# A change to a kernel

A Trainium2 kernel in raw Bass. Each change is traced through the code before it is run; then its result is given, and at the end why.

## The inputs

From the reference program:

~~~python
D_MODEL = 2048
BATCH = 1
SEQ = 128
DEPTH = 2
DEC_BATCH = 1
DEC_SEQ = 128
PAST_LEN = 128
GRID_W = 64
N_MIXERS = 2
N_HEADS = 16
HEAD_DIM = D_MODEL // N_HEADS
NA_ROWS_MAX = 8
NA_COLS = 16
RPB_R = 2 * NA_ROWS_MAX - 1
RPB_C = 2 * NA_COLS - 1
S5_CH = 16
S5_GROUPS = D_MODEL // S5_CH
S5_P = 64
Q_BLOCK = 128
EPS = 1e-6
DT_MIN = 0.001
DT_MAX = 0.1
kernel_name = "hybrid_na_s5_prefix_denoise_step"
_drawn_inputs = setup_inputs
def setup_inputs(seed: int = 0) -> dict:
    key = jax.random.key(seed)
    ks = jax.random.split(key, 32)
    f32 = jnp.float32
    d = D_MODEL
    sd = d ** -0.5
    def nrm(k, shape, s=1.0):
        return jax.random.normal(k, shape, f32) * s
    n_idx = jnp.arange(S5_P, dtype=f32)
    return {
        "x_prompt": nrm(ks[0], (BATCH, SEQ, d)),
        "x_sample": nrm(ks[1], (DEC_BATCH, DEC_SEQ, d)),
        "cache_l0_k": nrm(ks[2], (DEC_BATCH, PAST_LEN, N_HEADS, HEAD_DIM)),
        "cache_l0_v": nrm(ks[3], (DEC_BATCH, PAST_LEN, N_HEADS, HEAD_DIM)),
        "state_l1_s5": nrm(ks[4], (DEC_BATCH, 2, 2, S5_GROUPS, S5_P), 0.5),
        "c": nrm(ks[5], (DEC_BATCH, d)),
        "c_ctx": nrm(ks[6], (d,)),
        "l0_norm_g": 1.0 + nrm(ks[7], (d,), 0.1),
        "l0_w_ada": nrm(ks[8], (d, 3 * d), 0.5 * sd),
        "l0_b_ada": nrm(ks[9], (3 * d,), 0.01),
        "l0_w_in": nrm(ks[10], (d, 4 * d), sd),
        "l0_rpb": nrm(ks[11], (N_HEADS, RPB_R, RPB_C), 0.1),
        "l0_w_out": nrm(ks[12], (d, d), sd),
        "l1_norm_g": 1.0 + nrm(ks[13], (d,), 0.1),
        "l1_w_ada": nrm(ks[14], (d, 3 * d), 0.5 * sd),
        "l1_b_ada": nrm(ks[15], (3 * d,), 0.01),
        "l1_w_in": nrm(ks[16], (d, 2 * d), sd),
        "l1_a_re": -0.5 + nrm(ks[17], (2, S5_GROUPS, S5_P), 0.01),
        "l1_a_im": jnp.pi * n_idx + nrm(ks[18], (2, S5_GROUPS, S5_P), 0.01),
        "l1_log_dt": jax.random.uniform(ks[19], (2, S5_GROUPS), f32,
                                        minval=math.log(DT_MIN), maxval=math.log(DT_MAX)),
        "l1_b_re": nrm(ks[20], (2, S5_GROUPS, S5_P, S5_CH), (2.0 * S5_CH) ** -0.5),
        "l1_b_im": nrm(ks[21], (2, S5_GROUPS, S5_P, S5_CH), (2.0 * S5_CH) ** -0.5),
        "l1_c_re": nrm(ks[22], (2, S5_GROUPS, S5_CH, S5_P), (2.0 * S5_P) ** -0.5),
        "l1_c_im": nrm(ks[23], (2, S5_GROUPS, S5_CH, S5_P), (2.0 * S5_P) ** -0.5),
        "l1_d": nrm(ks[24], (d,)),
        "l1_w_glu": nrm(ks[25], (d, d), sd),
        "l1_b_glu": nrm(ks[26], (d,), 0.01),
        "l1_w_out": nrm(ks[27], (d, d), sd),
        "final_norm_g": 1.0 + nrm(ks[28], (d,), 0.1),
    }
def setup_inputs(seed=0):
    import zlib
    import numpy as np
    out = dict(_drawn_inputs(seed))
    spreads = {}
    factors = {'cache_l0_k': 2.937,
     'l0_b_ada': 4.257,
     'l0_rpb': 64.0,
     'l1_b_ada': 3.047,
     'l1_a_re': 20.615,
     'l1_b_glu': 64.0,
     'l1_c_re': 3.219,
     'l1_c_im': 3.234}
    for name, (base, spread) in spreads.items():
        noise = np.random.default_rng([zlib.crc32(name.encode()), seed]).standard_normal(out[name].shape)
        drawn = base * np.exp(spread * noise) if base else spread * noise
        out[name] = __import__('jax').numpy.asarray(drawn.astype(out[name].dtype))
    for name, factor in factors.items():
        out[name] = (out[name] * factor).astype(out[name].dtype)
    return out
~~~

## The kernel

This version passes the check below. Parts that the changes do not touch are left out, as marked.

~~~python
import math
from contextlib import ExitStack
import concourse.bass as bass
from concourse import mybir
import numpy as np
F32 = mybir.dt.float32
F32R = mybir.dt.float32r
ALU = mybir.AluOpType
ACT = mybir.ActivationFunctionType
AX = mybir.AxisListType.X
P = 128
D = 2048
KT = D // P
NS = 2
BN = 512
CK = 4
NCK = KT // CK
# ... lines 18 to 21 left out
GRID_W, NA_COLS, NA_ROWS = 64, 16, 8
NEG = -1e30
S5G, S5P, S5C = 128, 64, 16
CH = 4
NCH = P // CH
M2 = NS * NCH
NW = 4
NR = 16
GW = 2 * NR
NDL = 2 * CH - 1
NQ = 4 * NW
GQ = 2 * NR // 4
B_IN0, B_OUT0, B_IN1, B_GLU, B_OUT1, B_END = 0, 16, 20, 28, 32, 36
A_EARLY = 8
UB = 2 * NCK
NU = B_END * UB
AHEAD = 3
TG = KT // 2
STAGES = (B_IN0, B_OUT0, B_IN1, B_GLU, B_OUT1)
def table_units(n):
    if n < 12:
        steps = ((1, 3, 4, 7, 8), (11, 14, 15, 17, 18), (18, 21, 22, 27, 28))[n % 3] if n else (4, 6, 7, 9, 10)
        return tuple(UB * 4 * (n // 3) + u for u in steps)
    steps = ((2, 5, 6, 8, 9), (9, 11, 12, 14, 15), (16, 18, 19, 21, 22), (23, 25, 26, 28, 29))[n - 12]
# ... lines 46 to 49 left out
def ada_beside(b):
    if 0 <= b < 12:
        return 8 + b
# ... lines 53 to 74 stand in the diff
    return sum(1 + is_gate(ada_beside(x)) for x in range(b) if ada_beside(x) is not None)
def fin_bank(b):
    return 4 if b == B_IN1 else 7
def ada_order(b):
    return sum(ada_beside(x) is not None for x in range(b))
def build(nc, d):
    with ExitStack() as ctx:
        K = 1024
        def at(name, shape, off, dt=F32):
            return nc.alloc_sbuf_tensor_at(name, shape, dt, offset=16512 + off)
        def sem(name):
            return ctx.enter_context(nc.semaphore(name))
# ... lines 87 to 90 left out
        xhi = at("xhi", [P, KT, NS, P], 80 * K, F32R)
# ... lines 92 to 100 stand in the diff
        bT = at("bT", [P, 24, 4], m + 6 * K + 64)
# ... lines 102 to 110 left out
        ar = 176 * K
# ... lines 112 to 126 left out
        par = at("par", [P, 4, GQ, S5C], 62 * K)
        bs = at("bs", [P, 2, 4, P], m + 2 * K)
        apw = at("apw", [P, 2, CH + 1, S5G], ar + 20 * K + 256)
# ... lines 130 to 132 left out
        pw = at("pw", [P, 2, 2, CH, GQ], ar + 30 * K + 768)
        dm = at("dm", [P, 4, 2, S5C], ar + 31 * K + 256)
        tmp = at("tmp", [P, 18, S5G], 128 * K)
# ... lines 136 to 154 stand in the diff
        ps = ctx.enter_context(nc.psum_tensor("ps", [P, 8, BN], F32))
        band_d = nc.dram_tensor("band_scratch", (NW, 4, 4, 2, S5C, NDL * S5C), F32).ap()
        bt_d = nc.dram_tensor("btab_scratch", (NW, P, NR * 2 * P), F32).ap()
        ct_d = nc.dram_tensor("ctab_scratch", (NW, P, 4, 2 * CH * GQ * S5C), F32).ap()
        u_d = nc.dram_tensor("u_scratch", (NS * P, D), F32).ap()
# ... lines 160 to 166 stand in the diff
        s_ada0, s_ada1 = sem("ada_early_used"), sem("ada_used")
        s_cz, s_cond, s_adasb = sem("cond_zero"), sem("cond_ready"), sem("ada_sb")
        s_adaE, s_adaEout = sem("ada_early_fin"), sem("ada_early_out")
        s_adafin, s_adaout, s_bg = sem("ada_fin"), sem("ada_out"), sem("bgate_in")
# ... lines 171 to 177 stand in the diff
        s_ctout, s_dm, s_f = sem("c_stored"), sem("skip_in"), sem("s5_factors")
        s_band, s_bandsb, s_bandd, s_bandout = sem("band_pe"), sem("band_sb"), sem("band_d"), sem("band_stored")
        s_attin, s_kvout = sem("att_in"), sem("kv_out")
        s_qT, s_qTsb, s_kT, s_kTsb = sem("qT_pe"), sem("qT_sb"), sem("kT_pe"), sem("kT_sb")
# ... lines 182 to 185 left out
        s_u2, s_u2p = sem("u2_in"), sem("u2_ordered")
        s_uT, s_uTsb = sem("uT_pe"), sem("uT_sb")
        s_bt = [sem(f"btab_in{i}") for i in range(4)]
        s_kept, s_back = sem("x_gate_kept"), sem("x_gate_back")
        s_hyf, s_factors = sem("hy_forward"), sem("scan_factors")
        s_ct = [sem(f"ctab_in{i}") for i in range(2)]
        s_kd, s_h0, s_tact = sem("kd_in"), sem("h0_in"), sem("t_affine_act")
        s_S, s_Ssb = sem("S_pe"), sem("S_sb")
        s_scan, s_hy, s_y, s_ysb = sem("scan"), sem("hy"), sem("y_pe"), sem("y_sb")
        s_yout, s_yin = sem("y_stored"), [sem(f"y_in{i}") for i in range(NW)]
        s_yz = sem("y_times_z")
# ... lines 197 to 218 left out
        def _(sp):
# ... lines 220 to 226 left out
            def b_table_quarter(n):
# ... lines 228 to 232 left out
                if n >= 4:
                    sp.wait_ge(s_S, n - 3)
                sp.dma_start(btab[:, n % 4].rearrange("p r i c -> p (r i c)"),
                             bt_d[n // 4, :, n % 4 * 4 * 2 * P:(n % 4 + 1) * 4 * 2 * P]).then_inc(s_bt[n % 4], 16)
# ... lines 237 to 245 stand in the diff
                else:
                    sp.wait_ge(s_wused, 2 * (g - 3))
                sp.dma_start(raw[:, g % 4], d["w"][b, :, c]).then_inc(s_raw[g % 4], 16)
                b, half = (g // NCK - 1, 1) if g % NCK == 1 else (g // NCK, 0)
# ... lines 250 to 261 left out
        def _(pool):
            seq = chain(pool, s_pool)
            for name, dst in (("ldt", tmp[:, 0]), ("are", tmp[:, 1]), ("aim", tmp[:, 2])):
                pool.dma_start(dst, d[name]).then_inc(s_pole, 16)
            for st in range(NS):
                pool.dma_start(WA[:, st], d["x"][st]).then_inc(s_x, 16)
            pool.dma_start(dm[:], d["dm"][0]).then_inc(s_dm, 16)
# ... lines 269 to 284 stand in the diff
                    store_bands(w - 1)
                    pool.dma_start(dm[:], d["dm"][w]).then_inc(s_dm, 16)
                pool.wait_ge(s_bbm, n + 1)
                if n >= 1:
                    pool.wait_ge(s_band, n)
# ... lines 290 to 295 stand in the diff
                    if j == 0:
# ... lines 297 to 299 left out
                pool.wait_ge(s_ctm, 2 * (n + 1))
# ... lines 301 to 307 stand in the diff
                    for e in range(2):
                        p0 = 32 * j + 16 * e
                        pool.dma_start(band_d[w, :, j, e].rearrange("q c k -> c q k"),
                                       bands[p0:p0 + 16, :, e].rearrange("p q k c -> p q (k c)")).then_inc(s_bandout, 16)
# ... lines 312 to 318 stand in the diff
                for name, dst in (("bias", bias_b), ("kcT", kc_b), ("vc", vc_b)):
                    pool.dma_start(dst[:], d[name][hb]).then_inc(s_attin, 16)
# ... lines 321 to 366 left out
            def c_table_quarter(n):
                if n >= 2:
                    pool.wait_ge(s_y, n - 1)
                pool.dma_start(ctab[:, n % 2].rearrange("p i t g c -> p (i t g c)"), ct_d[n // 4, :, n % 4]).then_inc(s_ct[n % 2], 16)
            def local_table(w):
                if w >= 1:
                    pool.wait_ge(s_y, 4 * w)
                for e in range(2):
                    for s in range(CH):
                        p0 = e * CH * S5C + s * S5C
                        k0 = (CH - 1 - s) * S5C
                        pool.dma_start(kd[p0:p0 + S5C],
                                       band_d[w, :, :, e].rearrange("q j c k -> c (q j) k")[:, :, k0:k0 + 64]).then_inc(s_kd, 16)
            def store_u(w):
                wait_evacuated(pool, B_IN1 + w)
                for st in range(NS):
                    pool.dma_start(u_d[st * P:(st + 1) * P, w * BN:(w + 1) * BN], ub[w % 2][:, st]).then_inc(s_ubout[w % 2], 16)
                pool.wait_ge(s_ubout[w % 2], 32 * (w // 2 + 1))
            def load_u(w):
# ... lines 386 to 398 stand in the diff
                store_u(w)
                load_u(w)
                if w == 1:
# ... lines 402 to 427 stand in the diff
                               fso[:, ri].rearrange("g (d p) -> g d p", d=2)).then_inc(s_stout, 16)
# ... lines 429 to 431 left out
        def _(pe):
            mm = nc.tensor.matmul
            tr = nc.tensor.transpose
# ... lines 435 to 497 left out
            def transposed(i, g):
                n = TG * i + g
                src = (WA, WA, WA, Y, WA)[i]
                if i in (0, 2):
                    pe.wait_ge(s_xn, 4 * (i // 2) + g // 2 + 1)
                if i == 3:
                    pe.wait_ge(s_yin[g // 2], 16)
                if g >= AHEAD:
                    pe.wait_ge(s_xlo, n - AHEAD + 1)
                for k in range(2):
                    for st in range(NS):
# ... lines 509 to 516 stand in the diff
                    wait_evacuated(pe, b - 2)
                pe.wait_ge(s_lo, k0 + 1)
                s = k0 % 4
                for k in range(2):
                    kt = 2 * u + k
                    for st in range(NS):
                        acc = ps[:, 2 * (b % 2) + st]
                        mm(acc, xhi[:, kt, st], whi[:, s, k], start=kt == 0, stop=False)
                        mm(acc, xhi[:, kt, st], wlo[:, k0 // 2 % 4, k0 % 2, k], start=False, stop=False)
                        last = mm(acc, xlo[:, kt, st], whi[:, s, k], start=False, stop=kt == KT - 1)
                last.then_inc(s_wused, 1)
# ... lines 528 to 532 left out
            def attention(hb, b, u):
# ... lines 534 to 576 left out
            def modulation(b, u):
# ... lines 578 to 595 left out
                if a1 is not None and u % 4 == 3:
                    for c in (u // 2 - 1, u // 2):
                        if c == 0:
                            pe.wait_ge(s_adasb, A_EARLY + ada_order(b))
# ... lines 600 to 616 stand in the diff
                    pe.wait_ge(s_uTsb, 2 * (w + 1))
                pe.wait_ge(s_bt[q], 16 * (w + 1))
                if n >= 1:
                    pe.wait_ge(s_Ssb, 4 * n)
                for ri in range(2):
                    for k in range(4):
                        for e in range(2):
                            h = slice(e * M2, (e + 1) * M2)
                            c0 = (4 * ri + k) * M2
                            last = mm(ps[:, (4, 7)[e], c0:c0 + M2], btab[h, q, k, ri],
# ... lines 627 to 642 stand in the diff
                    for e in range(2):
                        h = slice(e * M2, (e + 1) * M2)
                        mm(out[k][e], utf[h, w, 4 * q + k], kd[h, 4 * q + k], start=k == 0, stop=False)
                for k in range(4):
# ... lines 647 to 692 stand in the diff
            act.wait_ge(s_const, 16 * 6)
            act.wait_ge(s_cz, 1)
            af(cT32[:, :, 0:NS], condT[:], ACT.Silu).then_inc(s_cond, 1)
# ... lines 696 to 723 left out
            def tables(k):
                for n in range(NQ):
                    units = table_units(n)
                    for half in range(2):
                        if k == units[1] + half:
                            if n >= 1:
                                act.wait_ge(s_bsout[half], 16 * n)
                            act.wait_ge(s_btT, 2 * n + half + 1)
                            af(bs[:, half].rearrange("p x c -> p (x c)"), ps[:, 5 + half], ACT.Copy).then_inc(s_bs, 1)
                            c0 = (n % 4 * 2 + half) * BN
                            act.wait_ge(s_bs, 2 * n + half + 1)
                            act.dma_start(bt_d[n // 4, :, c0:c0 + BN], bs[:, half].rearrange("p x c -> p (x c)")).then_inc(s_bsout[half], 16)
                    if k == units[3]:
                        if n >= 4 and n % 4 == 0:
                            act.wait_ge(s_bandout, 128 * (n // 4))
                        act.wait_ge(s_band, n + 1)
                        bank = ps[:, 5]
                        af(bands[:, n % 4, :, CH - 1:NDL], bank[:, 0:P].rearrange("p (e k c) -> p e k c", e=2, c=S5C), ACT.Copy)
                        af(bands[:, n % 4, :, 0:CH - 1], bank[:, P:2 * P].rearrange("p (e k c) -> p e k c", e=2, c=S5C)[
                            :, :, 0:CH - 1], ACT.Copy).then_inc(s_bandsb, 1)
# ... lines 744 to 816 left out
            def s5_ordered(w):
                act.wait_ge(s_u2, 64 * (w + 1))
                if w >= 1:
                    act.wait_ge(s_uT, 2 * w)
                for e in range(2):
                    dst = u2p[:].rearrange("p v (e t c) -> p v e t c", e=2, t=CH)[:, :, e]
                    af(dst, u2[:, :, e].rearrange("p t (v c) -> p v t c", c=S5C), ACT.Copy).then_inc(s_u2p, 1)
# ... lines 824 to 830 stand in the diff
                if n == 0:
                    act.wait_ge(s_kept, 32)
                    act.wait_ge(s_xn, 8)
# ... lines 834 to 888 stand in the diff
                    if ada_order(b) > 2:
                        act.wait_ge(s_adafin, fins(b - 1))
                    af(adasb[:, a % 2], ps[:, 4], ACT.Copy).then_inc(s_adasb, 1)
                if 0 <= b < B_OUT0:
                    attention(b // 4, b % 4, u)
                tables(k)
# ... lines 895 to 901 stand in the diff
                        w = b - B_IN1
# ... lines 903 to 909 left out
                    if B_IN1 + NW <= b < B_GLU:
                        c0 = (b - B_IN1 - NW) * BN
# ... lines 912 to 920 left out
                    if B_GLU <= b < B_OUT1:
                        for st in range(NS):
                            n = NS * (b - B_GLU) + st
                            act.wait_ge(s_evV, NS * (B_IN1 - B_OUT0) + n + 1)
# ... lines 925 to 933 stand in the diff
        def _(dve):
# ... lines 935 to 982 left out
            seq(tt(t0, t2, aim, ALU.mult))
            seq(tt(f_im, f_im, t0, ALU.subtract))
            tt(ff[:, 1], f_im, den, ALU.mult).then_inc(s_f, 1)
# ... lines 986 to 993 stand in the diff
                bre, bim = par[:, 0], par[:, 1]
                m2g = m2[:, 0:GQ * S5C].rearrange("p (g c) -> p g c", c=S5C)
                fre, fim = [ff[:, i, n * GQ:(n + 1) * GQ].unsqueeze(2).to_broadcast([P, GQ, S5C]) for i in range(2)]
# ... lines 997 to 1007 left out
                for ri in range(2):
                    out = bt[:, ri].rearrange("p g k -> p (g k)")
                    times(out, pw[:, 0, 0], bb[:, ri])
                    seq(times(m2[:], pw[:, 0, 1], bb[:, 1 - ri]))
# ... lines 1012 to 1017 stand in the diff
                def times(dst, power, v):
                    return tt(dst.rearrange("p (t g c) -> p t g c", t=CH, c=S5C),
# ... lines 1020 to 1038 left out
            def tables(k):
                for n in range(NQ):
                    units = table_units(n)
                    if k == units[0]:
                        b_table(n)
                    if k == units[2]:
                        c_table(n)
                    if k == units[4]:
                        add_diagonals(n)
# ... lines 1048 to 1121 left out
            def modulation(b, u):
                a0 = ada_beside(b - 1)
                if a0 is None or not (u == 3 or u == 5 and is_gate(a0)):
                    return
                part = (u - 3) // 2
                dve.wait_ge(s_adafin, fins(b - 1) + part + 1)
                i = a0 % 4
                if is_gate(a0):
                    dve.wait_ge(s_bg, 16 * (4 * (a0 // 12) + i + 1))
                    if a0 >= 12:
                        wait_evacuated(dve, b - 1)
                    tt(gate[:, part, i * BN:(i + 1) * BN], ps[:, fin_bank(b)], bgate[:], ALU.add).then_inc(s_adaout, 1)
                else:
                    val = ps[:, fin_bank(b), 0:4 * NS].rearrange("p (k s) -> p k s", s=NS)
                    scale = a0 % 12 >= 4
                    shift_or_scale((None, val) if scale else (val, None), a0 // 12, a0 - 4 * scale, 4 * i, 4, s_adaout)
            def residual(b, lay, buf):
                c0 = b % 4 * BN
# ... lines 1140 to 1143 left out
                for st in range(NS):
                    last = tt(X[:, st, c0:c0 + BN], X[:, st, c0:c0 + BN], buf[:, st], ALU.add)
# ... lines 1146 to 1214 stand in the diff
                    cols = slice(w * BN, (w + 1) * BN)
                    tt(WA[:, :, cols], WA[:, :, cols], Y[:, :, cols], ALU.mult).then_inc(s_yz, 1)
                    dve.wait_ge(s_yz, w + 1)
# ... lines 1218 to 1220 left out
                if u == UB - 1:
# ... lines 1222 to 1225 left out
                    if b == B_IN1 - 1:
# ... lines 1227 to 1233 stand in the diff
                            if n >= 2:
                                dve.wait_ge(s_gsig, n - 1)
                            tt(tg[:, st], ps[:, 2 * (b % 2) + st], bglu[:, c0:c0 + BN], ALU.add).then_inc(s_evV, 1)
                        for st in range(NS):
# ... lines 1238 to 1240 left out
                            tt(g_, g_, tg[:, 2 + st], ALU.mult).then_inc(s_g, 1)
                    if b == B_OUT1:
# ... lines 1243 to 1250 stand in the diff
                        for g in range(AHEAD):
# ... lines 1252 to 1299 left out
    c0 = np.clip(q % GRID_W - NA_COLS // 2, 0, GRID_W - NA_COLS)
# ... lines 1301 to 1309 left out
    st = i["state_l1_s5"][0].reshape(2, 2, NW, 2, NR, S5P)
    h0 = np.zeros((2, S5P, NW, 2, NR, 2, NS), f)
    h0[..., 1] = st.transpose(0, 5, 2, 1, 4, 3)
# ... lines 1313 to 1328 left out
~~~

## The check

Each version is built for the chip and then run in the instruction-level simulator with its race detector on. The run must end, and the outputs must be finite and agree with the reference within bounds. A version can fail by a data race, a semaphore race, a deadlock, NaN or inf, wrong values, a read of memory that it has not written, or a refusal by the build. The simulator fills memory that was never written with NaN and refuses most reads of bytes that still belong to an earlier tile.

## Change 1, to the kernel above

~~~diff
--- before.py
+++ after.py
@@ -53,22 +53,34 @@
     if B_OUT0 <= b < B_OUT0 + 4:
         return 20 + b - B_OUT0
     return None
-U_AT = tuple(UB * (B_IN1 + 1 + w) + 4 for w in range(NW))
-S_AT = tuple(x + 2 for x in U_AT[:2]) + (UB * 24 + 4, UB * 25 + 4)
-SCAN_AT = (S_AT[0] + 4, S_AT[1] + 4, S_AT[2] + 4, S_AT[3] + 4)
+B_PAIR = B_GLU
+ORDER_AT = tuple(UB * (B_IN1 + 1 + w) + 4 for w in range(NW))
+U_AT = tuple(x + 2 for x in ORDER_AT)
+S_AT = tuple(x + 2 for x in U_AT[:2]) + (198, 206)
+SCAN_AT = tuple(x + 4 for x in S_AT)
 TICKS = 2
-LAG = TICKS * (SCAN_AT[1] - SCAN_AT[0])
-SLOT = 2 * 2 * GW * NCH
 HY_AT = tuple(x + NCH // TICKS for x in SCAN_AT)
-Y_AT = tuple(x + 1 for x in HY_AT)
+Y_AT = tuple(x + 2 for x in HY_AT)
+X_AT = {226: 3, 230: 4, 231: 5, 234: 6, 235: 7}
+YZ_AT = (230, 231, 234, 236)
+BT_FROM = 84
+def place(k):
+    j = k - UB * B_PAIR
+    if 0 <= j < 2 * UB:
+        return B_PAIR + j // 2 % 2, 2 * (j // 4) + j % 2
+    return k // UB, k % UB
 def s5_at(starts, n, k):
     return next(((w, k - x) for w, x in enumerate(starts) if 0 <= k - x < n), None)
 def quarters_at(starts, k):
-    return [(w, q) for w, x in enumerate(starts) for q in range(4) if x + (q // 2 if w == NW - 1 else q) == k]
-def ahead(b, u):
-    if b != B_GLU:
-        return (u + AHEAD,) if u + AHEAD < TG else ()
-    return {0: (3,), 1: (4,), 2: (5,), 5: (6,), 6: (7,)}.get(u, ())
+    last = (0, 0, 2, 2) if starts is HY_AT else (0, 0, 1, 1)
+    return [(w, q) for w, x in enumerate(starts) for q in range(4) if x + (last[q] if w == NW - 1 else q) == k]
+def ahead(k):
+    b, u = k // UB, k % UB
+    if b in (B_PAIR, B_PAIR + 1):
+        return (X_AT[k],) if k in X_AT else ()
+    return (u + AHEAD,) if b in STAGES and u + AHEAD < TG else ()
+def stage(k):
+    return max(i for i, b in enumerate(STAGES) if UB * b <= k)
 def is_gate(a):
     return a % 12 >= 8
 def fins(b):
@@ -92,9 +104,9 @@
         xlo = at("xlo", [P, KT, NS, P], 96 * K, F32R)
         X = at("X", [P, NS, D], 112 * K)
         gate = at("gate", [P, NS, D], 128 * K)
-        WA = at("WA", [P, NS, D], 144 * K + 4 * LAG)
+        WA = at("WA", [P, NS, D], 144 * K)
         m = 160 * K
-        ident = at("ident", [P, P], m + 512)
+        ident = at("ident", [P, P], m)
         selbc = at("selbc", [P, NS, P], m + K)
         coef = at("coef", [P, NW, 2, 2, 2 * GW], m + 2 * K)
         sel2 = at("sel2", [P, NS], m + 6 * K)
@@ -136,19 +148,18 @@
         btab = at("btab", [P, 4, 4, 2, P], 48 * K)
         ctab = at("ctab", [P, 2, 2, CH, GQ, S5C], 64 * K)
         kd = at("kd", [P, NR, CH * S5C], 72 * K)
-        t12 = at("t12", [P, 4, 2, 2 * GW], 76 * K)
-        states = at("states", [P, 2 * SLOT + LAG], 112 * K)
-        sb = [states[:, i * (SLOT + LAG):i * (SLOT + LAG) + SLOT].rearrange("p (i x k) -> p i x k", i=2, k=NCH) for i in range(2)]
-        ub = [at(f"ub{i}", [P, NS, BN], (148 + 8 * i) * K + 4 * LAG) for i in range(2)]
+        t12 = at("t12", [P, 2, 2, 2, 2 * GW], 76 * K)
+        sb = at("sb", [P, 2, NCH, 2, 2 * GW], 112 * K)
+        ub = [at(f"ub{i}", [P, NS, BN], (148 + 8 * i) * K) for i in range(2)]
         utf = at("utf", [P, NW, NR, M2], ar)
-        hy = at("hy", [P, 2, 2, 16, NCH], ar + 16 * K)
+        hy = at("hy", [P, 2, 2, 8, NCH, NS], ar + 16 * K)
         u2p = at("u2p", [P, 8, 2 * CH * S5C], ar + 24 * K)
         h0 = at("h0", [P, NW, 2, 2 * GW], ar + 28 * K)
         fs = at("fs", [P, 2, S5G], ar + 30 * K)
         fso = at("fso", [P, 2, P], ar + 24 * K)
         u2 = at("u2", [P, CH, 2, P], m + 8 * K)
         ys = at("ys", [P, CH, NR * S5C], m + 12 * K)
-        Y = at("Y", [P, NS, D], 112 * K)
+        Y = at("Y", [P, NS, D], 48 * K)
         bglu = at("bglu", [P, D], ar)
         gfin = at("gfin", [P, D], ar + 8 * K)
         tg = at("tg", [P, 4, BN], ar + 16 * K)
@@ -160,7 +171,8 @@
         x_keep = nc.dram_tensor("x_keep", (P, NS * D), F32).ap()
         gate_keep = nc.dram_tensor("gate_keep", (P, NS * D), F32).ap()
         y_d = nc.dram_tensor("y_scratch", (NS * P, D), F32).ap()
-        s_const, s_pole, s_par, s_x = sem("const_in"), sem("poles_in"), sem("params_in"), sem("x_in")
+        s_const, s_pole, s_x = sem("const_in"), sem("poles_in"), sem("x_in")
+        s_parb, s_parc = sem("b_params_in"), sem("c_params_in")
         s_raw = [sem(f"raw_in{i}") for i in range(4)]
         s_araw = [sem(f"araw_in{i}") for i in range(2)]
         s_hi, s_lo, s_wused = sem("w_hi"), sem("w_lo"), sem("w_used")
@@ -171,7 +183,8 @@
         s_evA, s_evV = sem("acc_evacuated_act"), sem("acc_evacuated_dve")
         s_tp, s_taff, s_xhi, s_xlo = sem("t_pe"), sem("t_affine"), sem("x_hi"), sem("x_lo")
         s_dve, s_pool = sem("dve_order"), sem("pool_order")
-        s_ang, s_exp, s_pow, s_pw = sem("s5_angles"), sem("s5_exp"), sem("s5_powers"), sem("quarter_powers")
+        s_ang, s_exp, s_pow = sem("s5_angles"), sem("s5_exp"), sem("s5_powers")
+        s_pwb, s_pwc = sem("b_powers"), sem("c_powers")
         s_btm, s_btT, s_bs = sem("b_table"), sem("b_tr"), sem("b_staged")
         s_bsout = [sem(f"b_stored{i}") for i in range(2)]
         s_ctm, s_ends, s_bbm = sem("c_table"), sem("c_ends"), sem("bb_ready")
@@ -237,9 +250,10 @@
             for c in range(2):
                 sp.dma_start(araw[:, c], d["wada"][ada_beside(0), :, c]).then_inc(s_araw[c], 16)
             for g in range(B_END * NCK):
-                b, c = g // NCK, g % NCK
+                b, u = place(2 * g)
+                c = u // 2
                 for n in range(NQ):
-                    if g == (84 if n < 4 else (S_AT[n // 4 - 1] + n % 4 + 8) // 2):
+                    if g == (BT_FROM if n < 4 else (S_AT[n // 4 - 1] + n % 4 + 8) // 2):
                         b_table_quarter(n)
                 if g < 4:
                     sp.wait_ge(s_ada0, A_EARLY * NCK - 3 + g)
@@ -269,16 +283,19 @@
             seq(nc.gpsimd.memset(bbf[:], 0.0))
             seq(nc.gpsimd.memset(bbb[:], 0.0))
             fwd, bwd = slice(0, S5P), slice(S5P, P)
-            def quarter_inputs(n):
-                pool.dma_start(par[:], d["par"][n]).then_inc(s_par, 16)
+            def b_inputs(n):
+                a = apw[:, :, :, n * GQ:(n + 1) * GQ]
+                pool.dma_start(par[:, 0:2], d["par"][n, :, 0:2]).then_inc(s_parb, 16)
                 pool.wait_ge(s_pow, 1)
-                gs = slice(n * GQ, (n + 1) * GQ)
-                a = apw[:, :, :, gs]
                 seq(nc.gpsimd.tensor_copy(pw[fwd, 0], a[fwd][:, :, ::-1][:, :, 1:CH + 1]))
-                seq(nc.gpsimd.tensor_copy(pw[bwd, 0], a[bwd][:, :, 0:CH]))
+                nc.gpsimd.tensor_copy(pw[bwd, 0], a[bwd][:, :, 0:CH]).then_inc(s_pwb, 1)
+                pool.wait_ge(s_pwb, n + 1)
+            def c_inputs(n):
+                a = apw[:, :, :, n * GQ:(n + 1) * GQ]
+                pool.dma_start(par[:, 2:4], d["par"][n, :, 2:4]).then_inc(s_parc, 16)
                 seq(nc.gpsimd.tensor_copy(pw[fwd, 1], a[fwd][:, :, 1:CH + 1]))
-                nc.gpsimd.tensor_copy(pw[bwd, 1], a[bwd][:, :, ::-1][:, :, 0:CH]).then_inc(s_pw, 1)
-                pool.wait_ge(s_pw, n + 1)
+                nc.gpsimd.tensor_copy(pw[bwd, 1], a[bwd][:, :, ::-1][:, :, 0:CH]).then_inc(s_pwc, 1)
+                pool.wait_ge(s_pwc, n + 1)
             def quarter(n):
                 w = n // 4
                 if n >= 1 and n % 4 == 0:
@@ -290,6 +307,10 @@
                     pool.wait_ge(s_ctout, 16 * n)
                 seq(nc.gpsimd.tensor_copy(bbf[fwd], bb[fwd]))
                 seq(nc.gpsimd.tensor_copy(bbb[bwd], bb[bwd]))
+                if n + 1 < NQ:
+                    pool.wait_ge(s_btm, 2 * (n + 1))
+                    b_inputs(n + 1)
+                pool.wait_ge(s_parc, 16 * (n + 1))
                 for j in (0, CH + 1):
                     seq(nc.gpsimd.tensor_copy(ce[:, 0, j], par[:, 2]))
                     last = nc.gpsimd.tensor_scalar(ce[:, 1, j], par[:, 3], -1.0, None, ALU.mult)
@@ -301,7 +322,7 @@
                 pool.dma_start(ct_d[w, :, n % 4].rearrange("p (i x) -> p i x", i=2),
                                ce[:, :, 1:CH + 1].rearrange("p i t g c -> p i (t g c)")).then_inc(s_ctout, 16)
                 if n + 1 < NQ:
-                    quarter_inputs(n + 1)
+                    c_inputs(n + 1)
             def store_bands(w):
                 pool.wait_ge(s_bandd, 4 * (w + 1))
                 for j in range(4):
@@ -312,7 +333,8 @@
             def gate_bias(i):
                 pool.dma_start(bgate[:], d["bgate"][i].partition_broadcast(P)).then_inc(s_bg, 16)
             gate_bias(0)
-            quarter_inputs(0)
+            b_inputs(0)
+            c_inputs(0)
             for hb in range(NH // HB):
                 if hb >= 1:
                     pool.wait_ge(s_pv, hb)
@@ -386,13 +408,13 @@
                 if w >= 1:
                     pool.wait_ge(s_u2p, 2 * w)
                 for gh in range(2):
-                    for e in range(2):
-                        c0 = w * BN + e * 256 + gh * P
-                        pool.dma_start(u2[gh * M2:(gh + 1) * M2, :, e],
-                                       u_d[:, c0:c0 + P].rearrange("(m t) c -> m t c", t=CH)).then_inc(s_u2, 16)
+                    for st in range(NS):
+                        src = u_d[st * P:(st + 1) * P, w * BN:(w + 1) * BN]
+                        pool.dma_start(u2[gh * M2 + st:(gh + 1) * M2:NS],
+                                       src.rearrange("(k t) (e g c) -> k t e g c", t=CH, e=2, g=2)[:, :, :, gh]).then_inc(s_u2, 16)
                 pool.wait_ge(s_u2, 64 * (w + 1))
             def load_y(w):
-                pool.wait_ge(s_yout, 32 * (w + 1))
+                pool.wait_ge(s_yout, 64 * (w + 1))
                 cols = slice(w * BN, (w + 1) * BN)
                 pool.dma_start(Y[:, :, cols], y_d[:, cols].rearrange("(s p) c -> p s c", s=NS)).then_inc(s_yin[w], 16)
             for w in range(NW):
@@ -402,26 +424,27 @@
                     local_table(0)
                     c_table_quarter(0)
                     c_table_quarter(1)
-            for n in range(2, NQ - 2):
+            for n in range(2, 10):
                 c_table_quarter(n)
                 if n % 4 == 1:
                     local_table(n // 4)
+            pool.wait_ge(s_S, 4 * NW)
+            load_y(0)
+            load_y(1)
+            for n in range(10, 14):
+                c_table_quarter(n)
+            local_table(3)
             pool.dma_start(bglu[:], d["b_glu"].partition_broadcast(P)).then_inc(s_vec, 16)
+            load_y(2)
+            c_table_quarter(14)
+            c_table_quarter(15)
             pool.wait_ge(s_hy, 12)
-            pool.wait_ge(s_hyf, 12)
-            for w in range(3):
-                load_y(w)
-            c_table_quarter(NQ - 2)
-            c_table_quarter(NQ - 1)
+            pool.dma_start(X[:].rearrange("p s c -> p (s c)"), x_keep).then_inc(s_back, 16)
             load_y(3)
             pool.wait_ge(s_hy, 16)
-            pool.wait_ge(s_hyf, 16)
             pool.dma_start(gate[:].rearrange("p s c -> p (s c)"), gate_keep).then_inc(s_back, 16)
             pool.wait_ge(s_y, 4 * NW)
             pool.dma_start(gfin[:], d["g_fin"].partition_broadcast(P)).then_inc(s_vec, 16)
-            pool.wait_ge(s_tp, 4 * TG)
-            pool.wait_ge(s_yz, 4)
-            pool.dma_start(X[:].rearrange("p s c -> p (s c)"), x_keep).then_inc(s_back, 16)
             pool.wait_ge(s_fso, 1)
             for ri in range(2):
                 pool.dma_start(d["new_state"][:, ri].rearrange("d g p -> g d p"),
@@ -509,8 +532,7 @@
                         last = tr(ps[:, 5 + n % 3, (2 * k + st) * P:(2 * k + st + 1) * P],
                                   src[:, st, (2 * g + k) * P:(2 * g + k + 1) * P], ident[:])
                 last.then_inc(s_tp, 1)
-            def unit(b, u):
-                k0 = UB * b + u
+            def unit(k0, b, u):
                 if b in STAGES:
                     pe.wait_ge(s_xlo, TG * STAGES.index(b) + u + 1)
                 if u == 0 and b >= 2:
@@ -600,17 +622,16 @@
                         n = NCK * ada_order(b) + c
                         pe.wait_ge(s_araw[n % 2], 16 * (n // 2 + 1))
                         ada_chunk(4, araw[:, n % 2], c).then_inc(s_ada1, 1)
-            def s5_transposed(w, i):
-                n = 2 * w + i
-                if i == 0:
-                    pe.wait_ge(s_u2p, 2 * (w + 1))
-                if w == 0 and i == 0:
+            def s5_transposed(w):
+                pe.wait_ge(s_u2p, 2 * (w + 1))
+                if w == 0:
                     pe.wait_ge(s_adaout, fins(B_END))
-                if n >= 1:
-                    pe.wait_ge(s_uTsb, n)
-                for v in range(4):
-                    last = tr(ps[:, 5, v * P:(v + 1) * P], u2p[:, 4 * i + v], ident[:])
-                last.then_inc(s_uT, 1)
+                else:
+                    pe.wait_ge(s_uTsb, 2 * w)
+                for i in range(2):
+                    for v in range(4):
+                        last = tr(ps[:, 5 + i, v * P:(v + 1) * P], u2p[:, 4 * i + v], ident[:])
+                    last.then_inc(s_uT, 1)
             def s5_sums(w, q):
                 n = 4 * w + q
                 if q == 0:
@@ -627,16 +648,17 @@
                                       utf[h, w, 4 * q + k], start=True, stop=True)
                 last.then_inc(s_S, 1)
             def y_bank(n):
-                return ps[:, 6 if n < 4 * (NW - 1) else 4, 0:4 * M2]
+                return ps[:, 6 if n < 8 else 4, 0:4 * M2]
             def s5_outputs(w, q):
                 n = 4 * w + q
                 pe.wait_ge(s_hy, n + 1)
-                pe.wait_ge(s_hyf, n + 1)
                 pe.wait_ge(s_ct[n % 2], 16 * (n // 2 + 1))
                 pe.wait_ge(s_kd, 16 * 8 * (w + 1))
                 if n >= 1:
                     pe.wait_ge(s_ysb, n)
-                if n == 4 * (NW - 1):
+                if n == 0:
+                    pe.wait_ge(s_uTsb, 2 * NW)
+                if n == 8:
                     pe.wait_ge(s_Ssb, 4 * 4 * NW)
                 out = [[y_bank(n)[e * M2:(e + 1) * M2, k * M2:(k + 1) * M2] for e in range(2)] for k in range(4)]
                 for k in range(4):
@@ -647,46 +669,46 @@
                     for ri in range(2):
                         for e in range(2):
                             last = mm(out[k][e].rearrange("p (t c) -> p t c", c=S5C),
-                                      hy[:, n % 2, ri, 4 * k + 2 * e:4 * k + 2 * e + 2].rearrange("p x j -> p (x j)"),
+                                      hy[:, n % 2, ri, 2 * k + e].rearrange("p k s -> p (k s)"),
                                       ctab[:, n % 2, ri, :, 2 * k + e], start=False, stop=(k, ri) == (3, 1))
                 last.then_inc(s_y, 1)
             def s5_beside(k):
-                if s5_at(U_AT, 2, k):
-                    s5_transposed(*s5_at(U_AT, 2, k))
+                if k in U_AT:
+                    s5_transposed(U_AT.index(k))
+                for w, q in quarters_at(Y_AT, k):
+                    s5_outputs(w, q)
                 if s5_at(S_AT, 4, k):
                     s5_sums(*s5_at(S_AT, 4, k))
-                for w, q in quarters_at(Y_AT, k):
-                    s5_outputs(w, q)
-                if k == Y_AT[NW - 1] + 5:
+                if k == Y_AT[NW - 1] + 4:
                     pe.wait_ge(s_scan, NW)
                     pe.wait_ge(s_ysb, 4 * NW)
                     for ri in range(2):
                         last = tr(ps[:, 4, ri * P:(ri + 1) * P], fs[:, ri], ident[:])
                     last.then_inc(s_fsT, 1)
-            for b in range(B_END):
-                if b == B_OUT0:
+            for k in range(NU):
+                b, u = place(k)
+                if u == 0 and b == B_OUT0:
                     pe.wait_ge(s_og, 8)
-                if b == B_IN1:
+                if u == 0 and b == B_IN1:
                     pe.wait_ge(s_bandd, NQ)
                     pe.wait_ge(s_bs, 2 * NQ)
-                if b == B_GLU:
+                if u == 0 and b == B_GLU:
                     pe.wait_ge(s_uTsb, 2 * NW)
                     pe.wait_ge(s_Ssb, 4 * 4 * NW)
-                    pe.wait_ge(s_ysb, 4 * (NW - 1))
-                if b == B_OUT1:
+                    pe.wait_ge(s_ysb, 8)
+                if u == 0 and b == B_OUT1:
                     pe.wait_ge(s_g, 8)
-                if b in STAGES:
+                if u == 0 and b in STAGES:
                     for g in range(AHEAD):
                         transposed(STAGES.index(b), g)
-                for u in range(UB):
-                    for g in ahead(b, u) if b in STAGES else ():
-                        transposed(STAGES.index(b), g)
-                    unit(b, u)
-                    if b < B_OUT0:
-                        attention(b // 4, b, u)
-                    tables(UB * b + u)
-                    modulation(b, u)
-                    s5_beside(UB * b + u)
+                for g in ahead(k):
+                    transposed(stage(k), g)
+                unit(k, b, u)
+                if b < B_OUT0:
+                    attention(b // 4, b, u)
+                tables(k)
+                modulation(b, u)
+                s5_beside(k)
         @block.scalar
         def _(act):
             af = nc.scalar.activation
@@ -824,7 +846,7 @@
             def s5_transposed(w, i):
                 act.wait_ge(s_uT, 2 * w + i + 1)
                 dst = utf[:, w].rearrange("p (g v) m -> p v g m", g=2)[:, 4 * i:4 * i + 4]
-                af(dst, ps[:, 5].rearrange("p (v g m) -> p v g m", v=4, g=2), ACT.Copy).then_inc(s_uTsb, 1)
+                af(dst, ps[:, 5 + i].rearrange("p (v g m) -> p v g m", v=4, g=2), ACT.Copy).then_inc(s_uTsb, 1)
             def s5_sums(w, q):
                 n = 4 * w + q
                 act.wait_ge(s_S, n + 1)
@@ -834,55 +856,60 @@
                 if w >= 2:
                     act.wait_ge(s_scan, w - 1)
                     act.wait_ge(s_hy, 4 * (w - 2) + q + 1)
-                    act.wait_ge(s_hyf, 4 * (w - 2) + q + 1)
                 for e in range(2):
-                    bank = ps[:, (4, 7)[e]].rearrange("p (i r s k) -> p i r s k", i=2, r=4, k=NCH)
-                    dst = sb[w % 2][:, :, 16 * q:16 * q + 16].rearrange("p i (r e s) k -> p i r e s k", e=2, s=NS)[:, :, :, e]
-                    af(dst[0:S5P], bank[0:S5P], ACT.Copy).then_inc(s_Ssb, 1)
-                    af(dst[S5P:P], bank[S5P:P, :, :, :, ::-1], ACT.Copy).then_inc(s_Ssb, 1)
-            def s5_backward(w, q):
+                    bank = ps[:, (4, 7)[e]].rearrange("p (i r k s) -> p i r k s", i=2, r=4, s=NS)
+                    dst = sb[:, w % 2, :, :, 16 * q:16 * q + 16].rearrange("p k i (r e s) -> p i r e k s", e=2, s=NS)[:, :, :, e]
+                    nc.scalar.copy(dst[0:S5P], bank[0:S5P]).then_inc(s_Ssb, 1)
+                    nc.scalar.copy(dst[S5P:P], bank[S5P:P, :, :, ::-1]).then_inc(s_Ssb, 1)
+            def s5_entering(w, q):
                 n = 4 * w + q
                 act.wait_ge(s_scan, w + 1)
                 if n >= 2:
                     act.wait_ge(s_y, n - 1)
-                dst = hy[S5P:P, n % 2]
-                af(dst[:, :, :, NCH - 1], h0[S5P:P, w, :, 16 * q:16 * q + 16], ACT.Copy)
-                af(dst[:, :, :, 0:NCH - 1], sb[w % 2][S5P:P, :, 16 * q:16 * q + 16, 0:NCH - 1][:, :, :, ::-1],
-                   ACT.Copy).then_inc(s_hy, 1)
+                xs = slice(16 * q, 16 * q + 16)
+                first = h0[:, w, :, xs].rearrange("p i (x s) -> p i x s", s=NS)
+                src = sb[:, w % 2, 0:NCH - 1, :, xs].rearrange("p k i (x s) -> p i x k s", s=NS)
+                fwd, bwd = hy[0:S5P, n % 2], hy[S5P:P, n % 2]
+                af(fwd[:, :, :, 0], first[0:S5P], ACT.Copy)
+                af(bwd[:, :, :, NCH - 1], first[S5P:P], ACT.Copy)
+                nc.scalar.copy(fwd[:, :, :, 1:NCH], src[0:S5P])
+                nc.scalar.copy(bwd[:, :, :, 0:NCH - 1], src[S5P:P, :, :, ::-1]).then_inc(s_hy, 1)
             def s5_outputs(w, q):
                 n = 4 * w + q
                 if w >= 1 and q == 0:
-                    act.wait_ge(s_yout, 32 * w)
+                    act.wait_ge(s_yout, 64 * w)
                 act.wait_ge(s_y, n + 1)
-                bank = ps[:, 6 if n < 4 * (NW - 1) else 4, 0:4 * M2]
+                bank = ps[:, 6 if n < 8 else 4, 0:4 * M2]
                 dst = ys[:, :, 64 * q:64 * q + 64].rearrange("p t (r c) -> p t r c", r=4)
                 af(dst, bank.rearrange("p (r t c) -> p t r c", r=4, t=CH), ACT.Gelu_apprx_tanh).then_inc(s_ysb, 1)
                 if q == 3:
                     act.wait_ge(s_ysb, n + 1)
                     for e in range(2):
                         c0 = w * BN + e * 256
-                        act.dma_start(y_d[:, c0:c0 + 256].rearrange("(m t) c -> m t c", t=CH),
-                                      ys[e * M2:(e + 1) * M2]).then_inc(s_yout, 16)
+                        for st in range(NS):
+                            act.dma_start(y_d[st * P:(st + 1) * P, c0:c0 + 256].rearrange("(k t) c -> k t c", t=CH),
+                                          ys[e * M2 + st:(e + 1) * M2:NS]).then_inc(s_yout, 16)
             def s5_beside(k):
-                if s5_at(U_AT, 1, k):
-                    s5_ordered(s5_at(U_AT, 1, k)[0])
-                if s5_at(U_AT, 2, k):
-                    s5_transposed(*s5_at(U_AT, 2, k))
+                if k in ORDER_AT:
+                    s5_ordered(ORDER_AT.index(k))
+                if k in U_AT:
+                    for i in range(2):
+                        s5_transposed(U_AT.index(k), i)
                 for w, q in quarters_at(Y_AT, k):
                     s5_outputs(w, q)
                 for w, q in quarters_at(HY_AT, k):
-                    s5_backward(w, q)
+                    s5_entering(w, q)
                 if s5_at(S_AT, 4, k):
                     s5_sums(*s5_at(S_AT, 4, k))
-                if k == Y_AT[NW - 1] + 5:
+                if k == Y_AT[NW - 1] + 4:
                     act.wait_ge(s_fsT, 1)
                     af(fso[:].rearrange("p i c -> p (i c)"), ps[:, 4, 0:2 * P], ACT.Copy).then_inc(s_fso, 1)
             for k in range(-4, NU):
                 if k + 4 < NU:
                     split(k + 4)
-                b, u = k // UB, k % UB
-                for g in ahead(b, u) if b in STAGES else ():
-                    high(STAGES.index(b), g)
+                b, u = place(k) if k >= 0 else (-1, UB + k)
+                for g in ahead(k):
+                    high(stage(k), g)
                 if k >= 0 and u == 0 and ada_beside(b - 1) is not None:
                     a = ada_beside(b - 1)
                     act.wait_ge(s_ada1, NCK * ada_order(b))
@@ -895,7 +922,7 @@
                 s5_beside(k)
                 if u == UB - 1:
                     if 0 <= b < B_GLU and not B_OUT0 <= b < B_IN1:
-                        act.wait_ge(s_wused, UB * (b + 1))
+                        act.wait_ge(s_wused, k + 1)
                     if 0 <= b < B_OUT0:
                         evacuate_in0(b)
                     if B_IN1 <= b < B_IN1 + NW:
@@ -925,9 +952,9 @@
                             if n >= 2:
                                 act.wait_ge(s_g, n - 1)
                             af(tg[:, 2 + st], tg[:, st], ACT.Sigmoid).then_inc(s_gsig, 1)
-                    if b + 1 in STAGES:
+                    if k + 1 in [UB * x for x in STAGES]:
                         for g in range(AHEAD):
-                            high(STAGES.index(b + 1), g)
+                            high(STAGES.index((k + 1) // UB), g)
             act.wait_ge(s_stat, 26)
             scale_rows(2, X, WA)
         @block.vector
@@ -986,8 +1013,8 @@
             dve.wait_ge(s_f, 1)
             mean_squares(0)
             def b_table(n):
-                dve.wait_ge(s_par, 16 * (n + 1))
-                dve.wait_ge(s_pw, n + 1)
+                dve.wait_ge(s_parb, 16 * (n + 1))
+                dve.wait_ge(s_pwb, n + 1)
                 if n >= 1:
                     dve.wait_ge(s_ends, n)
                     dve.wait_ge(s_btT, 2 * n)
@@ -1012,6 +1039,8 @@
                     tt(out, out, m2[:], ALU.add if ri else ALU.subtract).then_inc(s_btm, 1)
                     dve.wait_ge(s_btm, 2 * n + ri + 1)
             def c_table(n):
+                dve.wait_ge(s_parc, 16 * (n + 1))
+                dve.wait_ge(s_pwc, n + 1)
                 if n >= 1:
                     dve.wait_ge(s_ctout, 16 * n)
                     dve.wait_ge(s_band, n)
@@ -1146,69 +1175,50 @@
                 last.then_inc(s_x2, 1)
                 dve.wait_ge(s_x2, b % 4 + 1 + 4 * lay)
             def scan(*steps):
-                (w, k), lanes = steps[0], len(steps)
-                for w_, k_ in steps:
-                    if k_ == 0:
-                        dve.wait_ge(s_Ssb, 4 * 4 * (w_ + 1))
-                        if w_ == 0:
+                chains = []
+                for w, k in steps:
+                    if k == 0:
+                        dve.wait_ge(s_Ssb, 4 * 4 * (w + 1))
+                        if w == 0:
                             dve.wait_ge(s_h0, 16)
                             dve.wait_ge(s_factors, 1)
-                first = w % 2 * (SLOT + LAG) + k
-                nxt = states[:, first - k:first - k + lanes * SLOT].rearrange("p (n x k) -> p n x k", n=2 * lanes, k=NCH)[:, :, :, k]
-                if k == 0:
-                    now = h0[:, w]
-                else:
-                    now = states[:, first - k:first - k + lanes * SLOT].rearrange("p (n x k) -> p n x k", n=2 * lanes, k=NCH)[:, :, :, k - 1]
-                t = t12[:, 0:2 * lanes]
-                seq(tt(t, coef[:, w:w + lanes].rearrange("p w s d x -> p (w s) d x"),
-                       now.unsqueeze(2).to_broadcast([P, 2 * lanes, 2, 2 * GW]), ALU.mult))
+                    now = h0[:, w] if k == 0 else sb[:, w % 2, k - 1]
+                    t = t12[:, w % 2]
+                    last = tt(t, coef[:, w], now.unsqueeze(2).to_broadcast([P, 2, 2, 2 * GW]), ALU.mult)
+                    chains.append((sb[:, w % 2, k], t))
+                seq(last)
                 for half in range(2):
-                    src = t12[:, half:2 * lanes:2]
-                    out = nxt.rearrange("p (n d) x -> p n d x", d=2)
-                    seq(tt(out, out, src, ALU.add))
+                    for nxt, t in chains:
+                        last = tt(nxt, nxt, t[:, half], ALU.add)
+                    seq(last)
             def scanned(w):
-                fin = sb[w % 2][:, :, :, NCH - 1].rearrange("p i (r e s) -> p i e r s", e=2, s=NS)
+                fin = sb[:, w % 2, NCH - 1].rearrange("p i (r e s) -> p i e r s", e=2, s=NS)
                 for e in range(2):
                     g0 = w * GW + e * NR
                     last = nc.vector.tensor_copy(fs[:, :, g0:g0 + NR], fin[:, :, e, :, 0])
                 last.then_inc(s_scan, 1)
-            def s5_forward(w, q):
-                n = 4 * w + q
-                if q == 0:
-                    dve.wait_ge(s_scan, w + 1)
-                if n >= 2:
-                    dve.wait_ge(s_y, n - 1)
-                dst = hy[0:S5P, n % 2]
-                nc.vector.tensor_copy(dst[:, :, :, 0], h0[0:S5P, w, :, 16 * q:16 * q + 16])
-                nc.vector.tensor_copy(dst[:, :, :, 1:NCH],
-                                      sb[w % 2][0:S5P, :, 16 * q:16 * q + 16, 0:NCH - 1]).then_inc(s_hyf, 1)
             def s5_beside(k):
-                for w, q in quarters_at(HY_AT, k):
-                    s5_forward(w, q)
                 for i in range(TICKS):
                     due = [(w, TICKS * (k - x) + i) for w, x in enumerate(SCAN_AT) if 0 <= TICKS * (k - x) + i < NCH]
-                    if len(due) == 2 and due[0][0] % 2 == 0 and due[0][1] - due[1][1] == LAG and due[1][1] > 0:
+                    if due:
                         scan(*due)
-                    else:
-                        for step in due:
-                            scan(step)
                     for w, step in due:
                         if step == NCH - 1:
                             scanned(w)
             for k in range(-4, NU):
                 if k + 4 < NU:
                     split(k + 4)
-                b, u = k // UB, k % UB
-                for g in ahead(b, u) if b in STAGES else ():
-                    i = STAGES.index(b)
+                b, u = place(k) if k >= 0 else (-1, UB + k)
+                for g in ahead(k):
+                    i = stage(k)
                     if i in (0, 2) and g % 2 == 0:
                         modulated(i, g)
                     low(i, g)
                 if k >= 0:
                     modulation(b, u)
                 s5_beside(k)
-                if b == B_GLU and u >= 4:
-                    w = u - 4
+                if k in YZ_AT:
+                    w = YZ_AT.index(k)
                     if w == 0:
                         wait_evacuated(dve, B_GLU - 1)
                     dve.wait_ge(s_yin[w], 16)
@@ -1227,7 +1237,7 @@
                         mean_squares(1)
                     if B_GLU <= b < B_OUT1:
                         c0 = (b - B_GLU) * BN
-                        dve.wait_ge(s_wused, UB * (b + 1))
+                        dve.wait_ge(s_wused, k + 1)
                         dve.wait_ge(s_vec, 32)
                         for st in range(NS):
                             n = NS * (b - B_GLU) + st
@@ -1243,8 +1253,8 @@
                         dve.wait_ge(s_back, 32)
                     if b >= B_OUT1:
                         residual(b, 1, tg)
-                    if b + 1 in STAGES:
-                        i = STAGES.index(b + 1)
+                    if k + 1 in [UB * x for x in STAGES]:
+                        i = STAGES.index((k + 1) // UB)
                         if i in (0, 2):
                             for g in range(0, AHEAD, 2):
                                 modulated(i, g)
~~~

### Trace

1. Hunks in order.
   - Schedule constants: `ORDER_AT`, `U_AT`, `S_AT`, `SCAN_AT`, `HY_AT`, `Y_AT`, `X_AT`, `YZ_AT`, `place`, `ahead`, `stage`.
   - Layout: WA to 144K, `ident` to m, one `sb` at 112K, reshaped `t12` and `hy`, Y to 48K.
   - Semaphores: `s_par` and `s_pw` split in two.
   - SP: weight order by `place`.
   - Pool: `b_inputs`/`c_inputs`, `u2` loads per sample, `s_yout` counted in 64s, late loads reordered.
   - PE: transposes into banks 5 and 6, `y_bank` split at n=8, new `hy` slices, loop over k.
   - ACT: (k s) copies, `s5_entering` replaces two halves, four y stores.
   - DVE: scan in joint chains, `s5_forward` removed, yz moved.

2. Ticks, with UB=8. ORDER 172, 180, 188, 196; U 174, 182, 190, 198; S 176, 184, 198, 206; SCAN 180, 188, 202, 210; HY 196, 204, 218, 226; Y 198, 206, 220, 228. For w=3, HY runs at 226, 226, 228, 228 and Y at 228, 228, 229, 229.

3. Space. `sb` holds 2·32·2·64 floats = 32768 B, so 112K to 144K: slot 0 is X's 16K and slot 1 is gate's. WA is 144K to 160K; `ident` takes m to m+512, below `selbc` at m+1K. Old LAG was 2·8=16 floats, so WA used to end at m+64; whether a hidden name lies in m+64..m+512 stands in left out lines. `t12` is 2K at 76K, after `kd` (72K to 76K). `hy` is 2·2·8·32·2 floats = 8K, as before.

4. Does Y at 48K clobber `btab` (also 48K to 64K)? Pool has `pool.wait_ge(s_S, 4 * NW)` before `load_y(0)`, and PE had waited each `s_bt` before those sums. Both the writes and reads of `btab` are finished.

5. X comes back into slot 0 after `s_hy` 12. Slot 0 serves w=0 and w=2; `s5_entering(2,3)` is increment 12, and ACT had waited `s_scan` 3, which follows the DVE copy into `fs`. Gate overwrites slot 1 only after `s_hy` 16. No later reader of either slot remains.

6. Sample order. `u2[gh * M2 + st:(gh + 1) * M2:NS]` puts m = 2k+st, so m is (k s). The source gives [32,4,2,128], matching the destination; four DMAs of 16 make 64 per w. The bank of 512 splits as i2, r4, k32, s2, matching `c0 = (4 * ri + k) * M2`. `hy` x index 2k+e equals (r e), and its (k s) columns agree with `utf`. The y stores take partitions e·64+st in steps of 2, rows (k t). The backward halves reverse axis 3, which is k in both views. The layouts agree.

7. Scan arithmetic. Old code took `t12[:, half:2*lanes:2]`, selecting the source index; `t[:, half]` is the same [P,2,64]. Two chains use `t12[:, 0]` and `t12[:, 1]`. `seq(last)` awaits only the last operation: does the first chain's write remain open? The VectorE queue is strict FIFO by the Trainium skill's PSUM page, and the waited instruction is the later of the two, so the earlier has finished too. w and w+1 have different parity, so the joint chains never share a slot.

8. Slot reuse. ACT sums(2,q) at 198+q wait `s_scan` 1 (done at tick 195) and `s_hy` q+1 (196+q). sums(3,q) at 206+q wait `s_scan` 2 (203) and `s_hy` 5+q (204+q). Each quarter overwrites only the x range already read.

9. `hy` reuse. `s5_entering` n waits `s_y` n-1, so y(n-2) is finished. At 228 ACT does outputs(3,0) and (3,1), then entering(3,2), needing `s_y` 13; PE y(3,0) needs `s_hy` 13, met at 226. PE y(3,1) needs `s_ysb` 13 from ACT's first output. No circle. The four copies of a quarter sit on one FIFO engine with the increment on the last; the removed `s_hyf` waits concerned only the half ACT now writes.

10. PSUM. Banks 5 and 6 take uT; y n<8 uses bank 6, and `if n == 0` waits `s_uTsb` 8. At 198 PE runs the w=3 transpose before y(0,0), and ACT its copies before output(0,0), so it can be met. From n=8 y uses bank 4 after `s_Ssb` 64 (sums end at 209). GLU transposes use 5 to 7 after `s_uTsb` 8, `s_Ssb` 64 and `s_ysb` 8. The last transpose to bank 4 at 232 waits `s_ysb` 16. Old table and modulation readers are covered by `s_bs`, `s_bandd` and `s_adaout`.

11. Pool order as a deadlock question. c quarters 2..9 need `s_y` up to 8 (tick 209); `load_y(1)` needs `s_yout` 128 (209); c10 needs `s_y` 9 (220) while PE first uses it at 222. c13 and `local_table(3)` need `s_y` 12 (223), used from 228. c14 needs `s_y` 13, c15 `s_y` 14, used at 229. `load_y(3)` follows 229 and is used at 234. Every producer comes earlier.

12. SP. `btab` quarter 12 goes at g=103 and waits `s_S` 9 (tick 198); quarter 15 at g=104 waits 12 (201). Weight g=103 is needed at 206, so SP is not caught.

13. Pairing. k=224..227 give (28,0),(28,1),(29,0),(29,1); k=237 gives (28,7); k=239 gives (29,7). SP uses `place(2 * g)` and c=u//2, the same pair PE multiplies. Banks 0,1 and 2,3 stay apart. Activations: g=3 at 226 used at 229; g=5 at 231 used at 233; g=7 at 235 used at 237. `dve.wait_ge(s_wused, k + 1)` gives 238 and 240, correct for both evacuations. `tg` overlays `hy`, but unit 237 follows PE's y(3,3) at 229, and matmuls finish in program order.

14. Multiplications `YZ_AT`: each waits `s_yin[w]`; w=3 at 236 precedes the evacuation at 237. `bglu` overlays `utf` w=0,1 after `s_y` 12 and `s_S` 16; `gfin` overlays w=2,3 after `s_y` 16.

15. Table inputs. `b_inputs(n+1)` waits `s_btm` 2(n+1), after DVE's last use of `pw[:, 0]` and `par[:, 0:2]`. `c_inputs(n+1)` follows `s_ctm` 2(n+1) and Pool's own chained reads. DVE waits `s_parb`, `s_pwb`, `s_parc`, `s_pwc`, and Pool waits `s_parc` before reading `par[:, 2]`. b_table(n) needs nothing from quarter(n), so the new `s_btm` wait has no circle.

16. Operand legality. The `nc.scalar.copy` views have four free dims (i, r, k, s) beside the partition. The Trainium skill's SBUF page describes an operand as a start address and step/num pairs in a 4-D layout; these have four element dims, and the printed three-dim copies keep `af`. The old `sb` copies were also written with four, but there s and k were contiguous in `sb`. The DMA partition step of 2 is in dim 0, not a later dim. No refusal is derived.

17. Weighing. Riskiest access: X loaded over `sb` slot 0 while w=3 still runs; `pool.wait_ge(s_hy, 12)` closes it. Left: the four-dim copies and the unseen names near m. The forecast is a pass.

Verdict before the run: it passes the check (chance of passing: 80 in 100).

### Result

The version passed the check. It also gave the right result on a Trainium2 chip.

## Why change 1 passed

A near version deadlocked:

~~~text
DeadlockException: Deadlock detected!
simulate(): machine quiescent with 51 timeline(s) still parked — deadlock:
  core 0 I-11244: parked on SemWait { wait: SyncWait { sync_type: semaphore, id: 111, ant_name: Some("w_hi"), wait_mode: sem_ge_imm, wait_value: Some(204), wait_reg: None }, receive_overhead_ns: 7 }
  core 0 I-1307: parked on SemWait { wait: SyncWait { sync_type: semaphore, id: 192, ant_name: Some("y_pe"), wait_mode: sem_ge_imm, wait_value: Some(1), wait_reg: None }, receive_overhead_ns: 8 }
[cut]
~~~

From that version to this one:

~~~diff
--- before.py
+++ after.py
@@ -61,5 +61,5 @@
 TICKS = 2
 HY_AT = tuple(x + NCH // TICKS for x in SCAN_AT)
-Y_AT = tuple(x + 3 for x in HY_AT)
+Y_AT = tuple(x + 2 for x in HY_AT)
 X_AT = {226: 3, 230: 4, 231: 5, 234: 6, 235: 7}
 YZ_AT = (230, 231, 234, 236)
@@ -73,5 +73,6 @@
     return next(((w, k - x) for w, x in enumerate(starts) if 0 <= k - x < n), None)
 def quarters_at(starts, k):
-    return [(w, q) for w, x in enumerate(starts) for q in range(4) if x + (q // 2 if w == NW - 1 else q) == k]
+    last = (0, 0, 2, 2) if starts is HY_AT else (0, 0, 1, 1)
+    return [(w, q) for w, x in enumerate(starts) for q in range(4) if x + (last[q] if w == NW - 1 else q) == k]
 def ahead(k):
     b, u = k // UB, k % UB
@@ -675,8 +676,8 @@
                 if k in U_AT:
                     s5_transposed(U_AT.index(k))
+                for w, q in quarters_at(Y_AT, k):
+                    s5_outputs(w, q)
                 if s5_at(S_AT, 4, k):
                     s5_sums(*s5_at(S_AT, 4, k))
-                for w, q in quarters_at(Y_AT, k):
-                    s5_outputs(w, q)
                 if k == Y_AT[NW - 1] + 4:
                     pe.wait_ge(s_scan, NW)
~~~

The fragile place is ticks 198 and 199, where the chain of `s_y` and `s_Ssb` between PE and ACT can close on itself. On ACT, `s5_entering(0,2)` at 198 needs `s_y` 1 and stands before `s5_sums(2,0)`, which raises `s_Ssb` to 36. On PE, `s5_sums(2,1)` at 199 waits `s_Ssb` 36.

In the near version `Y_AT[0]` was 199, and PE ran `s5_sums(2,1)` before `s5_outputs(0,0)`. So PE waited for ACT's copy, ACT for `s_y` 1, and the output that raises it stood behind PE's wait. The message agrees: a park on `y_pe` 1 is likely that ACT wait, or Pool's `c_table_quarter(2)`, which waits the same value. The park on `w_hi` 204 is likely a weight-split consumer: ACT had split unit 202 at tick 198 and never reached unit 203.

Here `x + 2` puts `s5_outputs(0,0)` at 198, and the outputs loop stands before `s5_sums` on PE. Apart from Pool's early table loads (`s_ct` and `s_kd`), output 0 needs only `s_hy` 1 from tick 196 and the transposes placed earlier in both streams at 198. By the code, either of these two edits alone breaks this circle; neither alone was run. The `last` edit in `quarters_at` changes only w=3 and is no part of this circle. The rule comes from the code: each engine issues its stream in order, so a wait must not precede the work that leads to its own increment.

The trace in hindsight. The forecast was right. Steps 9 and 10 came closest: they checked `hy` reuse and the w=3 transposes against output 0 at 198. No step's conclusion is false here; step 12 gives PE's tick, 206, for weight g=103, though `split(k + 4)` already takes it at 202, still after the sums that SP waits for.

Step 9's "No circle" was worked out only for w=3 at 228. No step set `s5_sums(2,1)`'s `s_Ssb` 36 against `s5_entering(0,2)`'s `s_y` 1, the circle the near version met. The result settles, for the build and this run, the four-dim copies of step 16 and the unseen names near m of step 3, which rested on left-out lines.

To carry over. When work of one pipeline stage is moved to a new tick beside another stage, list for each engine the order of waits and increments at the first ticks where both stages run, and look for a wait placed before the output that its own producer needs.
